# A change to a kernel

A Trainium2 kernel in raw Bass. Each change is traced through the code before it is run; then its result is given, and at the end why.

## The inputs

From the reference program:

~~~python
D_MODEL = 1024
BATCH = 1
SEQ = 512
DEPTH = 1
DEC_BATCH = 8
DEC_SEQ = 4
PAST_LEN = 1024
PAGE_SIZE = 128
HEAD_DIM = 64
CONV_CH = D_MODEL // 4
WINDOWS = (128, 512, 2048)
DILATIONS = (1, 4, 16)
N_DIL_GROUPS = len(WINDOWS)
HEADS_PER_GROUP = (D_MODEL - CONV_CH) // (N_DIL_GROUPS * HEAD_DIM)
N_ATTN_HEADS = N_DIL_GROUPS * HEADS_PER_GROUP
ATTN_WIDTH = N_ATTN_HEADS * HEAD_DIM
N_STEPS = WINDOWS[0] // DILATIONS[0]
N_KEYS = N_STEPS + 1
BLK = 128
CONV_K = 3
N_BUCKETS = 32
MAX_DISTANCE = WINDOWS[-1]
N_EXPERTS = 64
TOP_K = 8
N_ROUTE_GROUPS = 8
TOPK_GROUPS = 4
D_EXPERT = D_MODEL // 4
ROUTED_SCALE = 2.5
MOE_CHUNK = 512
RMS_EPS = 1e-6
N_PROJ = 3 * ATTN_WIDTH + 3 * CONV_CH
kernel_name = 'hymba_dilated_swa_shortconv_moe_step'
~~~

The reference program's inputs, by name, type and shape:

~~~text
x_prompt: float32 [1, 512, 1024]
x_sample: float32 [8, 4, 1024]
c_prompt: float32 [1, 1024]
c_sample: float32 [8, 1024]
cache_k_w128: float32 [1, 8, 128, 4, 64]
cache_v_w128: float32 [1, 8, 128, 4, 64]
cache_k_w512: float32 [1, 8, 512, 4, 64]
cache_v_w512: float32 [1, 8, 512, 4, 64]
cache_k_w2048: float32 [1, 8, 1024, 4, 64]
cache_v_w2048: float32 [1, 8, 1024, 4, 64]
state_conv: float32 [1, 8, 2, 256]
rel_bias: float32 [32, 12]
norm1_g: float32 [1, 1024]
norm2_g: float32 [1, 1024]
w_ada: float32 [1, 1024, 6144]
b_ada: float32 [1, 6144]
w_in: float32 [1, 1024, 3072]
q_norm_g: float32 [1, 64]
k_norm_g: float32 [1, 64]
conv_w: float32 [1, 3, 256]
w_o: float32 [1, 1024, 1024]
w_router: float32 [1, 1024, 64]
b_router: float32 [1, 64]
w_gate_e: float32 [1, 64, 1024, 256]
w_up_e: float32 [1, 64, 1024, 256]
w_down_e: float32 [1, 64, 256, 1024]
w_gate_s: float32 [1, 1024, 256]
w_up_s: float32 [1, 1024, 256]
w_down_s: float32 [1, 256, 1024]
~~~

## The kernel

This version passes the check below. Parts that the changes do not touch are left out, as marked.

~~~python
from contextlib import ExitStack
import numpy as np
import concourse.bass as bass
from concourse import mybir
F32 = mybir.dt.float32
BF16 = mybir.dt.bfloat16
I32 = mybir.dt.int32
ALU = mybir.AluOpType
ACT = mybir.ActivationFunctionType
AX = mybir.AxisListType.X
P = 128
D = 1024
KD = D // P
SEQ = 512
DIL = 4
PT_ = SEQ // DIL
B = 8
T = 4
NS = B * T
NTOK = SEQ + NS
TILES = 5
SAMPLE = 4
ORDER = [4, 0, 1, 2, 3]
G = 3
H = 4
DH = 64
GW = H * DH
AW = G * GW
CC = 256
NE = 64
FE = 256
NPROJ = 3 * AW + 3 * CC
WB = (128, 512, 1024)
DILS = (1, 4, 16)
STEPS = 128
NEG = -1.0e30
EPS = 1e-6
SEC = 6 * D
ADA_W = 256
ADA_N = SEC // ADA_W
ADA_1 = 2 * D // ADA_W
PJ_W = 384
WO_W = (384, 384, 256)
RING = 3
KB = 3
VB = 7
SLOT = KD * PJ_W
NVEC = 9
VL = 2 * P
KEYS = (128, 128, 64)
SEG = tuple(k + NS for k in KEYS)
SOFF = (0, SEG[0], SEG[0] + SEG[1])
SW = sum(SEG)
HROW = D + NE
TR = NTOK + P
ET = 2
MAXT = NE + NTOK * 8 // P + ET
def bucket(dist):
    if dist < 16:
        return dist
    large = 16 + int(np.float32(np.log(np.float32(dist) / np.float32(16))) / np.float32(np.log(2048 / 16))
                     * np.float32(16))
    return min(large, 31)
CST = {}
# ... lines 65 to 69 left out
CSTW = _off
def constants():
    c = np.zeros((P, CSTW), np.float32)
    def put(name, a):
        o, w = CST[name]
        c[:, o:o + w] = a
# ... lines 76 to 142 left out
KSEG = (((0, 0, 256), (1, 256, 384)), ((1, 0, 128), (2, 128, 384)))
def row_writes():
    out, total, sample_q = [], [0, 0, 0], 0
    for z in range(20):
        sample = ORDER[z % 5] == SAMPLE
        if z < 10:
            sample_q += 16 * sample
            out.append(("q", sample_q) if sample else (None, 0))
        else:
            total[z % 3] += 16 if sample else 32
            out.append((z % 3, total[z % 3]))
    return out, total
KN_OUT, KOUT = row_writes()
YB = (0, 1, 4, 5)
def ring_items():
    items = [("ada", i) for i in range(ADA_1)]
    for c in range(NPROJ // PJ_W):
        items += [("proj", c), ("ada", ADA_1 + 2 * c), ("ada", ADA_1 + 2 * c + 1)]
    items += [("wo", 0), ("wo", 1), ("wo", 2), ("sgate", 0), ("sup", 0), ("sdown", 0)]
    return items
def build(nc, a, out):
    (y_p, y_s, kp0, vp0, kp1, vp1, kp2, vp2, conv_p, ks0, vs0, ks1, vs1, ks2, vs2, conv_s) = out
    k_prompt, v_prompt, k_sample, v_sample = (kp0, kp1, kp2), (vp0, vp1, vp2), (ks0, ks1, ks2), (vs0, vs1, vs2)
    k_cache = (a["cache_k_w128"], a["cache_k_w512"], a["cache_k_w2048"])
    v_cache = (a["cache_v_w128"], a["cache_v_w512"], a["cache_v_w2048"])
    mods_d = nc.dram_tensor("mods_d", [1 + B, SEC], F32, kind="Internal").ap()
    new_d = nc.dram_tensor("new_d", [3, NS, AW], F32, kind="Internal").ap()
    bias_d = nc.dram_tensor("bias_d", [G * H, NVEC * VL], F32, kind="Internal").ap()
    h2_d = nc.dram_tensor("h2_d", [TR, HROW], F32, kind="Internal").ap()
    y_d = nc.dram_tensor("y_d", [TR, D], F32, kind="Internal").ap()
# ... lines 173 to 179 left out
    with ExitStack() as ctx:
        mem = ctx.enter_context(nc.sbuf_tensor("mem", [P, 53100], F32))
        top = [0]
        def take(n):
            top[0] += n
            assert top[0] <= 53100, top[0]
            return top[0] - n
        def at(off, *dims, parts=P):
            n = int(np.prod(dims))
            v = mem[0:parts, off:off + n]
            if len(dims) == 2:
                v = v.rearrange("p (a b) -> p a b", a=dims[0])
            elif len(dims) == 3:
                v = v.rearrange("p (a b c) -> p a b c", a=dims[0], b=dims[1])
            return v
        def tensor(*dims, parts=P):
            return at(take(int(np.prod(dims))), *dims, parts=parts)
        def sem(name):
            return ctx.enter_context(nc.semaphore(name))
# ... lines 199 to 207 left out
        ring = [at(m_ring + SLOT * i, SLOT) for i in range(RING)]
# ... lines 209 to 238 left out
        cst = tensor(CSTW)
        def const(name, parts=P, w=None):
            o, width = CST[name]
            return cst[0:parts, o:o + (w or width)]
        cT = tensor(KD * (1 + B))
# ... lines 244 to 267 left out
        RW = TILES * NE
# ... lines 269 to 295 left out
        pb = [ctx.enter_context(nc.psum_tensor(f"pb{i}", [P, 512], F32)) for i in range(8)]
        s_cst, s_oh, s_in, s_x = sem("s_cst"), sem("s_oh"), sem("s_in"), sem("s_x")
        s_ring = [sem(f"s_ring{i}") for i in range(RING)]
# ... lines 299 to 301 left out
        s_ada, s_mrow, s_each = sem("s_ada"), sem("s_mrow"), sem("s_each")
# ... lines 303 to 321 left out
        s_caches, s_newrows = sem("s_caches"), sem("s_newrows")
# ... lines 323 to 332 left out
                             "s_dn", "s_ya", "s_yd", "s_ixs", "s_sca"))
        s_ga = [sem(f"s_ga{i}") for i in range(ET)]
        s_wgu = [sem(f"s_wgu{i}") for i in range(ET)]
        s_wdn = [sem(f"s_wdn{i}") for i in range(ET)]
        s_lrow, s_all, s_yf, s_fin, s_yout = sem("s_lrow"), sem("s_all"), [sem(f"s_yf{i}") for i in range(TILES)], sem("s_fin"), sem("s_yout")
        block = ctx.enter_context(nc.Block())
        items = ring_items()
        def scale_of(i):
            return {1: "norm1_g", 4: "norm2_g"}.get(ADA_W * i // D)
        landed = []
        for n, (kind, i) in enumerate(items):
            dmas = 1 if kind != "ada" else 3 if scale_of(i) else 2
            landed.append((landed[n - RING] if n >= RING else 0) + 16 * dmas)
        def ada_row(n, q):
            return ring[n % RING][0:1 + B, KD * ADA_W + ADA_W * q:KD * ADA_W + ADA_W * (q + 1)]
        copies = []
        for caches, dsts in ((k_cache, k_sample), (v_cache, v_sample)):
            for g in range(G):
                per = (B, 2, 1)[g]
                for b in range(0, B, per):
                    copies.append((dsts[g][0, b:b + per].rearrange("b w h d -> b (w h d)")[:, 0:(WB[g] - T) * GW],
                                   caches[g][0, b:b + per].rearrange("b w h d -> b (w h d)")[:, T * GW:]))
        def ring_uses(kind, i):
            return items.index((kind, i))
        def tok(j):
            return slice(P * j, P * j + (NS if j == SAMPLE else P))
        def nt(j):
            return NS if j == SAMPLE else P
        def sc_row(n):
            return n // B, n % B
        def evac_count(z):
            return (s_pjq, z + 1) if z < 20 else (s_pjv, z - 19) if z < 34 else (s_cmul, z - 33)
        @block.sync
        def _(eng):
            eng.dma_start(cst[:], a["k_cst"]).then_inc(s_cst, 16)
            eng.dma_start(crow[0:1, :], a["c_prompt"]).then_inc(s_in, 16)
            eng.dma_start(crow[1:1 + B, :], a["c_sample"]).then_inc(s_in, 16)
            eng.dma_start(rows19[0:16, :], a["state_conv"].rearrange("z b j c -> (z b j) c")).then_inc(s_in, 16)
            eng.dma_start(rows19[16:19, :], a["conv_w"].rearrange("z j c -> (z j) c")).then_inc(s_in, 16)
            for n, (kind, i) in enumerate(items):
                if n >= RING:
                    k0, i0 = items[n - RING]
                    if k0 == "ada":
                        eng.wait_ge(s_mrow, i0 + 1)
                    elif k0 == "proj":
                        eng.wait_ge(s_pj, 5 * (i0 + 1) if i0 < 6 else 30 + 3 * (i0 - 5))
                    else:
                        eng.wait_ge(s_wo, 5 * (i0 + 1))
                slot = ring[n % RING]
                if kind == "ada":
                    dst = slot[:, 0:KD * ADA_W].rearrange("p (k n) -> p k n", k=KD)
                    src = w_ada[:, :, ADA_W * i:ADA_W * (i + 1)]
                    cols = [a["b_ada"][:, ADA_W * i:ADA_W * (i + 1)]]
                    if scale_of(i):
                        c0 = ADA_W * i % D
                        cols.append(a[scale_of(i)][:, c0:c0 + ADA_W])
                    for q, col in enumerate(cols):
                        eng.dma_start(ada_row(n, q), col.to_broadcast([1 + B, ADA_W])).then_inc(s_ring[n % RING], 16)
                elif kind == "proj":
                    dst = slot.rearrange("p (k n) -> p k n", k=KD)
                    src = w_in[:, :, PJ_W * i:PJ_W * (i + 1)]
                elif kind == "wo":
                    dst = slot[:, 0:KD * WO_W[i]].rearrange("p (k n) -> p k n", k=KD)
                    src = w_o[:, :, sum(WO_W[:i]):sum(WO_W[:i + 1])]
                elif kind == "sdown":
                    dst = slot[:, 0:2 * D].rearrange("p (k n) -> p k n", k=2)
                    src = a["w_down_s"].rearrange("z (k p) n -> p (z k) n", p=P)
                else:
                    dst = slot[:, 0:KD * FE].rearrange("p (k n) -> p k n", k=KD)
                    src = a["w_gate_s" if kind == "sgate" else "w_up_s"].rearrange("z (k p) n -> p (z k) n", p=P)
                eng.dma_start(dst, src).then_inc(s_ring[n % RING], 16)
                if n == RING:
                    for r in range(DIL):
                        eng.dma_start(x_t[:, r, :], xp[r]).then_inc(s_x, 16)
                    eng.dma_start(x_t[0:NS, SAMPLE, :], xs).then_inc(s_x, 16)
            eng.wait_ge(s_pjv, 10)
            for r in range(DIL):
                for g in range(G):
                    skip = max(0, SEQ - WB[g]) // DIL
                    dst = v_prompt[g].rearrange("z y (l r) h d -> (z y r) l (h d)", r=DIL)[r]
                    eng.dma_start(dst, v_r[skip:P, r, GW * g:GW * (g + 1)]).then_inc(s_vout, 16)
            eng.dma_start(new_d[2], v_r[0:NS, SAMPLE, :]).then_inc(s_vout, 16)
            for i in range(3):
# ... lines 416 to 430 left out
            def weights(s, e, i):
                eng.wait_ge(s_up, ET * i + s + 1)
                for q, name in ((0, "w_gate_e"), (1, "w_up_e")):
                    eng.dma_start(wgu[s][:, q], a[name][0, bass.ds(e, 1)].rearrange("e (k p) f -> p (e k) f", p=P)
                                  ).then_inc(s_wgu[s], 16)
                eng.wait_ge(s_dn, 2 * (ET * i + s + 1))
                eng.dma_start(wdn[s], a["w_down_e"][0, bass.ds(e, 1)].rearrange("e (k p) n -> p (e k) n", p=P)
                              ).then_inc(s_wdn[s], 16)
# ... lines 439 to 453 left out
            for j, tt in enumerate(ORDER):
                eng.wait_ge(s_fin, j + 1)
                eng.dma_start(ys if tt == SAMPLE else yp[tt], yf[tt][0:nt(tt), :]).then_inc(s_yout, 16)
            eng.wait_ge(s_caches, 16 * len(copies))
            eng.wait_ge(s_newrows, 16 * 6)
            eng.wait_ge(s_yout, 16 * TILES)
        @block.gpsimd
        def _(eng):
# ... lines 462 to 466 left out
            eng.dma_start(relb[0:32, :], a["rel_bias"]).then_inc(s_oh, 16)
            eng.dma_start(gq[:], a["q_norm_g"].to_broadcast([P, DH])).then_inc(s_small, 16)
            eng.dma_start(gk[:], a["k_norm_g"].to_broadcast([P, DH])).then_inc(s_small, 16)
            eng.dma_start(br[:], a["b_router"].to_broadcast([P, NE])).then_inc(s_small, 16)
            eng.wait_ge(s_bev, 5)
            eng.dma_start(bias_d, bv[:]).then_inc(s_bvw, 16)
            def mod_out(i):
                eng.wait_ge(s_mrow, i + 1)
                eng.dma_start(mods_d[:, ADA_W * i:ADA_W * (i + 1)], mrow[:, i % 4, :]).then_inc(s_modw[i % 4], 16)
            def bcast(dst, sec, sample):
                src = mods_d[1:1 + B, D * sec:D * (sec + 1)] if sample else mods_d[0:1, D * sec:D * (sec + 1)]
                if sample:
                    for t in range(T):
                        yield dst[t:NS:T, :], src
                else:
                    yield dst, src.to_broadcast([P, D])
# ... lines 483 to 503 left out
            def bias_table(h):
                for g, v0, nv in ((0, 0, 7), (1, 7, 1), (2, 8, 1)):
                    src = bass.AP(tensor=bias_d.tensor, offset=((g * H + h) * NVEC + v0) * VL,
                                  ap=[[1, P], [VL, nv], [1, P]])
                    eng.dma_start(tb[h % 2][:, v0:v0 + nv, :], src).then_inc(s_tb[h % 2], 16)
            bias_table(0)
            bias_table(1)
            def values(n):
                g, b = sc_row(n)
                if n >= VB:
                    eng.wait_ge(s_spv, n - VB + 1)
                w = KEYS[g]
                rows = v_cache[g][0, b].rearrange("(l r) h d -> l (r h d)", r=DILS[g])
                eng.dma_start(v_buf[n % VB][0:w, 0:(GW if g == 0 else D)], rows[0:w, 0:(GW if g == 0 else D)]
                              ).then_inc(s_vb[n % VB], 16)
# ... lines 519 to 530 left out
            for i in range(4):
                eng.wait_ge(s_modw[i], 16 * ((ADA_N - ADA_1) // 4))
            for s in (1, 0):
                for i, sec in ((0, 2), (1, 4), (2, 3)):
                    for dst, src in bcast(m2[s][i], sec, s == 1):
                        eng.dma_start(dst, src).then_inc(s_m2, 16)
            eng.dma_start(wr[:], a["w_router"].rearrange("z (k p) e -> p (z k) e", p=P)).then_inc(s_wr, 16)
            eng.wait_ge(s_add, 16)
# ... lines 539 to 544 left out
            for s in range(2):
                for dst, src in bcast(g2[s], 5, s == 1):
                    eng.dma_start(dst, src).then_inc(s_g2, 16)
            eng.wait_ge(s_zw, 16)
            for i in range(2):
# ... lines 550 to 556 left out
            def gather(s, t):
                eng.wait_ge(s_ix, gathers)
                eng.reg_add(gathers, gathers, 1)
                eng.wait_ge(s_meta, 1)
                eng.indirect_dma_start(out=xg[s][:], out_offset=None, in_=h2_d,
                                       in_offset=bass.IndirectOffsetOnAxis(ap=ix[s][:, 0:1], axis=0)
                                       ).then_inc(s_ga[s], 16)
# ... lines 564 to 567 left out
            with eng.Fori(0, groups) as i:
                for s in range(ET):
# ... lines 570 to 579 left out
                    eng.indirect_dma_start(out=y_d, out_offset=bass.IndirectOffsetOnAxis(ap=ixs[s][:, 0:1], axis=0),
                                           in_=yo[s][:], in_offset=None, compute_op=ALU.add).then_inc(s_sca, 16)
            eng.wait_ge(s_sca, 16 * ET * groups + 16)
            for s in range(ET):
# ... lines 584 to 586 left out
        def _(eng):
            eng.wait_ge(s_in, 16 * 4)
            eng.activation(csig[:], crow[:], ACT.Sigmoid).then_inc(s_csig, 1)
            eng.wait_ge(s_cT, 2)
            eng.activation(cT[:], pb[6][:, 0:72], ACT.Copy).then_inc(s_smallT, 1)
            eng.activation(t19[:].rearrange("p a b -> p (a b)"), pb[6][:, 192:230], ACT.Copy).then_inc(s_smallT, 1)
            for i in range(ADA_1):
# ... lines 594 to 624 left out
            def qk_out(z):
                c, tt = z // 5, ORDER[z % 5]
                n = nt(tt)
                eng.wait_ge(s_qkp, z + 1)
                dst = (qT, kT)[c // 2][:, 3 * (c % 2):3 * (c % 2) + 3, tok(tt)]
                eng.activation(dst, pb[2 + z % 2][:, 0:3 * n].rearrange("p (k n) -> p k n", k=3),
                               ACT.Copy).then_inc(s_qk, 1)
                if tt == SAMPLE:
                    eng.dma_start(new_d[c // 2, :, PJ_W * (c % 2):PJ_W * (c % 2 + 1)], kn[z % 3][0:NS, :]
                                  ).then_inc(s_qout if c < 2 else s_kout[z % 3], 16)
                elif c >= 2:
                    for g, lo, hi in KSEG[c % 2]:
                        skip = max(0, SEQ - WB[g]) // DIL
                        base = PJ_W * (c % 2) - GW * g
                        dst = k_prompt[g].rearrange("z y (l r) h d -> (z y r) l (h d)", r=DIL)[tt]
                        eng.dma_start(dst[:, base + lo:base + hi], kn[z % 3][skip:P, lo:hi]
                                      ).then_inc(s_kout[z % 3], 16)
            for c in range(8):
                for j, tt in enumerate(ORDER if c < 6 else range(3)):
                    n = nt(tt)
                    z = 5 * c + j if c < 6 else 30 + 3 * (c - 6) + j
                    if z < 20:
                        eng.wait_ge(s_pj, z + 1)
                        if z >= 2:
                            eng.wait_ge(s_var, z - 1)
                        eng.activation(sq[z % 2][0:n, :], pb[z % 2][0:n, 0:PJ_W], ACT.Square).then_inc(s_sq, 1)
                        eng.wait_ge(s_var, z + 1)
                        eng.activation(ssq[z % 2][0:n, :], ssq[z % 2][0:n, :], ACT.Sqrt).then_inc(s_sd, 1)
# ... lines 653 to 656 left out
                    elif z < 34:
                        eng.wait_ge(s_pj, z + 1)
                        dst = (uT, gT)[(z - 30) // 2][:, z % 2, :]
                        eng.activation(dst[:, 0:SEQ], pb[z % 2][:, :], ACT.Copy)
                        eng.activation(dst[:, SEQ:NTOK], pb[2 + z % 2][:, 0:NS], ACT.Copy).then_inc(s_pjv, 1)
                    if 1 <= z <= 20:
                        if z == 1:
                            eng.wait_ge(s_bvw, 16)
                        qk_out(z - 1)
                    if 2 <= z < 2 + len(copies):
                        eng.dma_start(*copies[z - 2]).then_inc(s_caches, 16)
            eng.wait_ge(s_snew, 1)
            for o in range(2):
                eng.activation(stn[:].rearrange("p g (e o n) -> p o g e n", e=2, o=2)[:, o],
                               pb[6 + o][0:NS, 0:2 * NS * G].rearrange("p (g e n) -> p g e n", g=G, e=2),
                               ACT.Copy).then_inc(s_snT, 1)
            eng.wait_ge(s_csT, 1)
            eng.activation(cso[:], pb[5][0:18, 0:CC], ACT.Copy).then_inc(s_cso, 1)
            eng.wait_ge(s_cso, 1)
            eng.dma_start(conv_p.rearrange("z y j c -> (z y j) c"), cso[0:2, :]).then_inc(s_cout, 16)
            eng.dma_start(conv_s.rearrange("z b j c -> (z b j) c"), cso[2:18, :]).then_inc(s_cout, 16)
            eng.wait_ge(s_smx, 1)
            eng.activation(sp[:], sp[:], ACT.Exp, bias=snm, accum_out=szs).then_inc(s_sex, 1)
            for u in range(18):
                if u < 16:
                    eng.wait_ge(s_mx, u + 1)
                    i = u % 2
                    eng.activation(sc_t[i][:], sc_t[i][:], ACT.Exp, bias=nmx[:, i:i + 1],
                                   accum_out=zs[:, i:i + 1]).then_inc(s_ex, 1)
                if u >= 2:
                    h, r = (u - 2) // 4, (u - 2) % 4
# ... lines 688 to 723 left out
            def sigmoid(j):
                tt = ORDER[j]
                eng.wait_ge(s_lg, j + 1)
                eng.activation(r_sc[0:nt(tt), NE * tt:NE * (tt + 1)], pb[4 + j % 2][0:nt(tt), 0:NE], ACT.Sigmoid
                               ).then_inc(s_sc, 1)
# ... lines 729 to 754 left out
            def x_evac(s, t):
                eng.wait_ge(s_tp, 2 * t + 1)
                eng.activation(xT[s][:, 0:4, :], pb[4][:, :].rearrange("p (k n) -> p k n", k=4), ACT.Copy
                               ).then_inc(s_xa, 1)
# ... lines 759 to 774 left out
        @block.tensor
        def _(eng):
            ident, flip = const("ident"), const("flip")
            def turn(dst, src, parts):
                return eng.transpose(dst, src, ident[0:parts, 0:parts])
            def ring_in(n):
                eng.wait_ge(s_ring[n % RING], landed[n])
            eng.wait_ge(s_cst, 16)
            eng.wait_ge(s_cs, 1)
            for k in range(KD):
                last = turn(pb[6][:, 9 * k:9 * k + 9], csig[:, P * k:P * (k + 1)], 9)
            last.then_inc(s_cT, 1)
            turn(pb[6][:, 192:211], rows19[:, 0:P], 19)
            turn(pb[6][:, 211:230], rows19[:, P:CC], 19).then_inc(s_cT, 1)
            def ada(i):
                n = ring_uses("ada", i)
                ring_in(n)
                w = ring[n % RING][:, 0:KD * ADA_W].rearrange("p (k n) -> p k n", k=KD)
                if i >= 2:
                    eng.wait_ge(s_mrow, i - 1)
                for k in range(KD):
                    mm = eng.matmul(pb[4 + i % 2][0:1 + B, 0:ADA_W], lhsT=cT[:, 9 * k:9 * k + 9], rhs=w[:, k, :],
                                    start=(k == 0), stop=(k == KD - 1))
                mm.then_inc(s_ada, 1)
            def to_tokens(i):
                eng.wait_ge(s_mrow, i + 1)
                if i >= 2:
                    eng.wait_ge(s_m1, i - 1)
                each = const("each", parts=1 + B)
                eng.matmul(pb[6 + i % 2][:, 0:ADA_W], lhsT=each[:, 0:P], rhs=mrow[:, i % 4, :], start=True, stop=True)
                eng.matmul(pb[6 + i % 2][0:NS, ADA_W:2 * ADA_W], lhsT=each[:, P:P + NS], rhs=mrow[:, i % 4, :],
                           start=True, stop=True).then_inc(s_each, 1)
            eng.wait_ge(s_smallT, 2)
# ... lines 808 to 824 left out
            eng.wait_ge(s_bev, 9)
            eng.wait_ge(s_m1, ADA_1)
            for g in range(G):
                for t in range(T):
# ... lines 829 to 841 left out
            def qk_turn(z):
                tt = ORDER[z % 5]
                n = nt(tt)
                eng.wait_ge(s_kn, z + 1)
                if z >= 2:
                    eng.wait_ge(s_qk, z - 1)
                for m in range(3):
                    to, rows = pb[2 + z % 2][:, n * m:n * (m + 1)], kn[z % 3][0:n, P * m:P * (m + 1)]
                    if z < 10 and tt != SAMPLE:
                        last = eng.matmul(to, lhsT=rows, rhs=flip, start=True, stop=True)
                    else:
                        last = turn(to, rows, n)
                last.then_inc(s_qkp, 1)
            eng.wait_ge(s_hT, 2 * TILES)
            for c in range(8):
                n = ring_uses("proj", c)
                ring_in(n)
                w = ring[n % RING].rearrange("p (k n) -> p k n", k=KD)
                for j, tt in enumerate(ORDER if c < 6 else range(3)):
                    z = 5 * c + j if c < 6 else 30 + 3 * (c - 6) + j
                    if z >= 2:
                        eng.wait_ge(*evac_count(z - 2))
                    if c < 6:
                        for k in range(KD):
                            mm = eng.matmul(pb[z % 2][0:nt(tt), 0:PJ_W], lhsT=hT[:, k, tok(tt)], rhs=w[:, k, :],
                                            start=(k == 0), stop=(k == KD - 1))
                    else:
# ... lines 869 to 873 left out
                                            rhs=hT[:, k, SEQ:NTOK], start=(k == 0), stop=(k == KD - 1))
                    mm.then_inc(s_pj, 1)
                    if 1 <= z <= 20:
                        qk_turn(z - 1)
                    if z == 29:
                        eng.wait_ge(s_qk, 20)
                ada(ADA_1 + 2 * c)
                ada(ADA_1 + 2 * c + 1)
            eng.wait_ge(s_mrow, ADA_N)
            for h in (0, 2, 1, 3):
                for g in range(G):
                    hb, q = DH * (h % 2), 2 * g + h // 2
                    c0 = 2 * NS * g + NS * (h // 2)
                    mm = eng.matmul(pb[6 + h % 2][0:NS, c0:c0 + NS], lhsT=kT[hb:hb + DH, q, SEQ:NTOK],
# ... lines 888 to 976 left out
            eng.wait_ge(s_sO, 2)
            eng.wait_ge(s_conv, 4)
            eng.wait_ge(s_add, 16)
            for o in range(3):
                n = ring_uses("wo", o)
                ring_in(n)
                w = ring[n % RING][:, 0:KD * WO_W[o]].rearrange("p (k n) -> p k n", k=KD)
                for j, tt in enumerate(ORDER):
                    u = 5 * o + j
                    if u >= 2:
                        eng.wait_ge(s_wg, u - 1)
                    for k in range(KD):
                        mm = eng.matmul(pb[u % 2][0:nt(tt), 0:WO_W[o]], lhsT=catT[:, k, tok(tt)], rhs=w[:, k, :],
                                        start=(k == 0), stop=(k == KD - 1))
                    mm.then_inc(s_wo, 1)
            eng.wait_ge(s_wr, 16)
            def router(j):
                tt = ORDER[j]
                eng.wait_ge(s_h2T, 2 * j + 2)
                if j >= 2:
                    eng.wait_ge(s_sc, j - 1)
                for k in range(KD):
                    mm = eng.matmul(pb[4 + j % 2][0:nt(tt), 0:NE], lhsT=h2T[:, k, tok(tt)], rhs=wr[:, k, :],
                                    start=(k == 0), stop=(k == KD - 1))
                mm.then_inc(s_lg, 1)
# ... lines 1002 to 1019 left out
            def ranks():
                eng.wait_ge(s_M, 1)
                eng.wait_ge(s_hs, 1)
                for k in range(TILES):
                    for j in range(k + 1):
                        eng.matmul(pb[3][:, NE * k:NE * (k + 1)], lhsT=upper if j == k else ones,
                                   rhs=r_m[:, NE * j:NE * (j + 1)], start=(j == 0), stop=(j == k))
                for j in range(TILES):
                    mm = eng.matmul(pb[3][:, RW:RW + NE], lhsT=ones, rhs=r_m[:, NE * j:NE * (j + 1)],
                                    start=(j == 0), stop=(j == TILES - 1))
                mm.then_inc(s_rank, 1)
            for f in range(2):
                if f:
                    ranks()
                    eng.wait_ge(s_sc, TILES)
                for q, n in ((0, n_g), (1, n_u)):
                    if f and q:
                        eng.wait_ge(s_ecol, 1)
                        turn(pb[3][0:1, RW:RW + P], ecol[:], P).then_inc(s_eT, 1)
                    w = ring[n % RING][:, 0:KD * FE].rearrange("p (k n) -> p k n", k=KD)
                    for k in range(KD):
                        eng.matmul(pb[4 * f + q][:, :], lhsT=w[:, k, P * f:P * (f + 1)], rhs=h2T[:, k, 0:SEQ],
                                   start=(k == 0), stop=(k == KD - 1))
                    for k in range(KD):
                        mm = eng.matmul(pb[4 * f + q + 2][:, 0:NS], lhsT=w[:, k, P * f:P * (f + 1)],
                                        rhs=h2T[:, k, SEQ:NTOK], start=(k == 0), stop=(k == KD - 1))
                    mm.then_inc(s_su, 1)
            for s in range(ET):
                eng.nop().then_inc(s_up, 1)
                eng.nop().then_inc(s_dn, 1)
                eng.nop().then_inc(s_dn, 1)
            ring_in(n_d)
            wd = ring[n_d % RING][:, 0:2 * D].rearrange("p (k n) -> p k n", k=2)
            eng.wait_ge(s_hs, 2)
            def shared_down(u):
                tt, half = ORDER[u // 2], u % 2
                if u >= 4:
                    eng.wait_ge(s_ysh, u - 3)
                for f in range(2):
                    mm = eng.matmul(pb[YB[u % 4]][0:nt(tt), :], lhsT=hs[:, f, tok(tt)], rhs=wd[:, f, 512 * half:512 * half + 512],
                                    start=(f == 0), stop=(f == 1))
                mm.then_inc(s_sd_, 1)
            eng.wait_ge(s_meta, 1)
            groups = eng.value_load(meta[0:1, P:P + 1], min_val=1, max_val=P // ET - 1)
            def slots(s, t):
                eng.wait_ge(s_oneh, t + 1)
                for k in range(TILES):
                    mm = eng.matmul(pb[6][:, 0:3], lhsT=oneh[s][:, k, :], rhs=slotb[:, 3 * k:3 * k + 3],
                                    start=(k == 0), stop=(k == TILES - 1))
                mm.then_inc(s_im, 1)
# ... lines 1070 to 1077 left out
            def x_turn(s, t, uses):
                eng.wait_ge(s_ga[s], 16 * uses)
                for k in range(KD):
                    mm = turn(pb[4 + k // 4][:, P * (k % 4):P * (k % 4 + 1)], xg[s][:, P * k:P * (k + 1)], P)
                    if k % 4 == 3:
                        mm.then_inc(s_tp, 1)
# ... lines 1084 to 1109 left out
        def _(eng):
            links = [0]
            def link(ins):
                links[0] += 1
                ins.then_inc(s_link, 1)
                eng.wait_ge(s_link, links[0])
# ... lines 1116 to 1121 left out
            for m in range(2):
                link(eng.tensor_copy(upS[:, m, :, 0:2], t19[:, m, 0:16].rearrange("p (b j) -> p b j", j=2)))
            eng.wait_ge(s_small, 48)
            link(eng.tensor_scalar(gq[:], gq[:], DH ** -0.5, None, ALU.mult))
            def ada_evac(i):
                n = ring_uses("ada", i)
                eng.wait_ge(s_ada, i + 1)
                if 4 <= i < ADA_1 + 4:
                    eng.wait_ge(s_each, i - 3)
                elif i >= 4:
                    eng.wait_ge(s_modw[i % 4], 16 * ((i - ADA_1) // 4))
                dst = mrow[:, i % 4, :]
                add = eng.tensor_tensor(dst, pb[4 + i % 2][0:1 + B, 0:ADA_W], ada_row(n, 0), ALU.add)
                if scale_of(i):
                    link(add)
                    add = eng.scalar_tensor_tensor(out=dst, in0=dst, scalar=1.0, in1=ada_row(n, 1), op0=ALU.add,
                                                   op1=ALU.mult)
                add.then_inc(s_mrow, 1)
            for i in range(ADA_1):
                ada_evac(i)
            eng.wait_ge(s_ss1, TILES)
            eng.tensor_scalar(ss1, ss1, 1.0 / D, EPS, ALU.mult, ALU.add).then_inc(s_var1, 1)
            eng.wait_ge(s_sd1, 1)
            link(eng.reciprocal(rs1, rs1))
            eng.wait_ge(s_m1, ADA_1)
            for j, tt in enumerate(ORDER):
                n, s = nt(tt), int(tt == SAMPLE)
# ... lines 1149 to 1157 left out
            def score(n):
                g, b = sc_row(n)
                w = KEYS[g]
                eng.wait_ge(s_kq[n % KB], 32 * (n // KB + 1))
                if n:
                    eng.wait_ge(s_sco, n)
                kk = k_buf[n % KB][0:w, 0:GW].unsqueeze(1).to_broadcast([w, T, GW]) if g == 0 else \
                    k_buf[n % KB][0:w, :].rearrange("p (t n) -> p t n", t=T)
                link(eng.tensor_tensor(prod[0:w, :].rearrange("p (t n) -> p t n", t=T), kk,
                                       q_buf[n % KB][0:w, :].rearrange("p (t n) -> p t n", t=T), ALU.mult))
                eng.tensor_reduce(st[0:w, g, :].rearrange("p (h b t) -> p b t h", h=H, b=B)[:, b],
                                  prod[0:w, :].rearrange("p (t h d) -> p t h d", t=T, h=H), AX, ALU.add
                                  ).then_inc(s_sco, 1)
            scored = 0
            for c in range(8):
# ... lines 1173 to 1205 left out
                        eng.tensor_tensor(upS[:, m, :, 2:2 + T], pb[2 + z % 2][:, 0:NS].rearrange("p (b t) -> p b t", t=T),
                                          uT[:, m, SEQ:NTOK].rearrange("p (b t) -> p b t", t=T), ALU.mult
                                          ).then_inc(s_cmul, 1)
                    if 10 <= z < 34:
                        score(scored)
                        scored += 1
                ada_evac(ADA_1 + 2 * c)
                ada_evac(ADA_1 + 2 * c + 1)
            assert scored == G * B
            eng.wait_ge(s_cmul, 2)
            for m in range(2):
                link(eng.tensor_copy(csx[:, m, 0:2], upP[:, m, SEQ:SEQ + 2]))
                eng.tensor_copy(csx[:, m, 2:18].rearrange("p (b j) -> p b j", j=2), upS[:, m, :, T:T + 2]
                                ).then_inc(s_csx, 1)
# ... lines 1220 to 1244 left out
            link(eng.reciprocal(srz, szs))
            eng.tensor_scalar(sp[:], sp[:], srz, None, ALU.mult).then_inc(s_sP, 1)
            def norm(u):
                i = u % 2
                eng.wait_ge(s_ex, u + 1)
                link(eng.reciprocal(rz[:, i:i + 1], zs[:, i:i + 1]))
                eng.tensor_scalar(sc_t[i][:], sc_t[i][:], rz[:, i:i + 1], None, ALU.mult).then_inc(s_P, 1)
            for u in range(16):
                h, r, i = u // 4, u % 4, u % 2
# ... lines 1254 to 1270 left out
            def inverse_rms(j):
                tt = ORDER[j]
                n = nt(tt)
                eng.wait_ge(s_ss2, j + 1)
                eng.tensor_scalar(ss2[0:n, tt:tt + 1], ss2[0:n, tt:tt + 1], 1.0 / D, EPS, ALU.mult, ALU.add
                                  ).then_inc(s_var2, 1)
                eng.wait_ge(s_sd2, j + 1)
                link(eng.reciprocal(rs2[0:n, tt:tt + 1], rs2[0:n, tt:tt + 1]))
            def second_norm(j):
                tt = ORDER[j]
                n, s = nt(tt), int(tt == SAMPLE)
                if j >= 2:
                    eng.wait_ge(s_h2p, 2 * j - 2)
                    eng.wait_ge(s_h2w[j % 2], 16 * (j // 2))
                link(eng.scalar_tensor_tensor(out=h2_row[j % 2][0:n, :], in0=x_t[0:n, tt, :], scalar=rs2[0:n, tt:tt + 1],
                                              in1=m2[s][1][0:n, :], op0=ALU.mult, op1=ALU.mult))
                eng.tensor_tensor(h2_row[j % 2][0:n, :], h2_row[j % 2][0:n, :], m2[s][2][0:n, :], ALU.add
                                  ).then_inc(s_h2, 1)
# ... lines 1289 to 1309 left out
            link(eng.tensor_copy(slotb[:, 0:15], const("slot")[:, 0:15]))
            eng.wait_ge(s_sc, TILES)
            def r3(v):
                return v.rearrange("p (k n) -> p k n", k=TILES)
# ... lines 1314 to 1322 left out
            def r4(v):
                return v.rearrange("p (k g h) -> p k g h", k=TILES, g=8)
# ... lines 1325 to 1342 left out
            def shared_mul(f):
                eng.wait_ge(s_su, 2 * f + 2)
                eng.wait_ge(s_sg, f + 1)
                eng.tensor_tensor(hs[:, f, 0:SEQ], pb[4 * f + 1][:, :], sg[:, f, 0:SEQ], ALU.mult)
                eng.tensor_tensor(hs[:, f, SEQ:NTOK], pb[4 * f + 3][:, 0:NS], sg[:, f, SEQ:NTOK], ALU.mult
                                  ).then_inc(s_hs, 1)
# ... lines 1349 to 1380 left out
            def one_hot(s, t):
                e = eng.value_load(meta[0:1, bass.ds(t, 1)], min_val=0, max_val=NE - 1)
                for k in range(TILES):
                    last = eng.tensor_scalar(oneh[s][:, k, :], const("iota"), r_pos[:, bass.ds(e + NE * k, 1)],
                                             const("negt")[:, bass.ds(t, 1)], ALU.subtract, ALU.is_equal)
                last.then_inc(s_oneh, 1)
            def rows(s, t):
                eng.wait_ge(s_im, t + 1)
                link_rows(eng.tensor_scalar(imt[:, 0:1], pb[6][:, 2:3], const("negdummy"), const("dummy"), ALU.mult,
                                            ALU.add), 2 * t + 1)
                link_rows(eng.tensor_tensor(imt[:, 1:2], imt[:, 0:1], pb[6][:, 0:1], ALU.add), 2 * t + 2)
                eng.tensor_tensor(ix[s], imt[:, 1:2], pb[6][:, 1:2], ALU.add).then_inc(s_ix, 1)
            def link_rows(ins, count):
                ins.then_inc(s_lrow, 1)
                eng.wait_ge(s_lrow, count)
            def x_evac(s, t, uses):
                eng.wait_ge(s_tp, 2 * t + 2)
                eng.tensor_copy(xT[s][:, 4:8, :], pb[5][:, :].rearrange("p (k n) -> p k n", k=4)).then_inc(s_xd, 1)
                e = eng.value_load(meta[0:1, bass.ds(t, 1)], min_val=0, max_val=NE - 1)
                eng.wait_ge(s_ga[s], 16 * uses)
                if not isinstance(t, int):
                    eng.wait_ge(s_ya, t)
                eng.tensor_copy(gcol[s], xg[s][:, bass.ds(e + D, 1)]).then_inc(s_gc, 1)
# ... lines 1404 to 1414 left out
            with eng.Fori(0, groups) as i:
                for s in range(ET):
# ... lines 1417 to 1425 left out
                    eng.wait_ge(s_dn, 2 * ET + 2 * t + 2)
                    eng.tensor_scalar(yo[s][:, 512:D], pb[3][:, :], gcol[s], None, ALU.mult).then_inc(s_yd, 1)
                    eng.wait_ge(s_sca, 16 * t + 16)
                    eng.tensor_copy(ixs[1 - s], ix[1 - s]).then_inc(s_ixs, 1)
# ... lines 1430 to 1435 left out
_OUTS = ([(1, SEQ, D), (B, T, D)] + [(1, 1, min(w, SEQ), H, DH) for w in (128, 128, 512, 512, 2048, 2048)]
         + [(1, 1, 2, CC)] + [(1, B, min(w, 1024), H, DH) for w in (128, 128, 512, 512, 2048, 2048)]
         + [(1, B, 2, CC)])
def kernel(**inputs):
# ... lines 1440 to 1446 left out
    for n, x in arrays.items():
        feeds[f"in_{n}"] = x
        aps[n] = nc.dram_tensor(f"in_{n}", x.shape, mybir.dt.from_np(x.dtype), kind="ExternalInput").ap()
    outs = [nc.dram_tensor(f"out_{i}", s, F32, kind="ExternalOutput").ap() for i, s in enumerate(_OUTS)]
# ... lines 1451 to 1454 left out
~~~

## The check

Each version is built for the chip and then run in the instruction-level simulator with its race detector on. The run must end, and the outputs must be finite and agree with the reference within bounds. A version can fail by a data race, a semaphore race, a deadlock, NaN or inf, wrong values, a read of memory that it has not written, or a refusal by the build. The simulator fills memory that was never written with NaN and refuses most reads of bytes that still belong to an earlier tile.

## Change 1, to the kernel above

~~~diff
--- before.py
+++ after.py
@@ -156,10 +156,19 @@
 YB = (0, 1, 4, 5)
 def ring_items():
     items = [("ada", i) for i in range(ADA_1)]
-    for c in range(NPROJ // PJ_W):
-        items += [("proj", c), ("ada", ADA_1 + 2 * c), ("ada", ADA_1 + 2 * c + 1)]
+    slots = [i % RING for i in range(ADA_1)]
+    chunks = NPROJ // PJ_W
+    items += [("proj", 0)]
+    slots += [0]
+    for c in range(chunks):
+        if c + 1 < chunks:
+            items += [("proj", c + 1)]
+            slots += [(c + 1) % 2]
+        items += [("ada", ADA_1 + 2 * c), ("ada", ADA_1 + 2 * c + 1)]
+        slots += [2, 2]
     items += [("wo", 0), ("wo", 1), ("wo", 2), ("sgate", 0), ("sup", 0), ("sdown", 0)]
-    return items
+    slots += [0, 1, 2, 0, 1, 2]
+    return items, slots
 def build(nc, a, out):
     (y_p, y_s, kp0, vp0, kp1, vp1, kp2, vp2, conv_p, ks0, vs0, ks1, vs1, ks2, vs2, conv_s) = out
     k_prompt, v_prompt, k_sample, v_sample = (kp0, kp1, kp2), (vp0, vp1, vp2), (ks0, ks1, ks2), (vs0, vs1, vs2)
@@ -336,15 +345,20 @@
         s_wdn = [sem(f"s_wdn{i}") for i in range(ET)]
         s_lrow, s_all, s_yf, s_fin, s_yout = sem("s_lrow"), sem("s_all"), [sem(f"s_yf{i}") for i in range(TILES)], sem("s_fin"), sem("s_yout")
         block = ctx.enter_context(nc.Block())
-        items = ring_items()
+        items, slots_of = ring_items()
         def scale_of(i):
             return {1: "norm1_g", 4: "norm2_g"}.get(ADA_W * i // D)
+        def previous_in_slot(n):
+            same = [m for m in range(n) if slots_of[m] == slots_of[n]]
+            return same[-1] if same else None
         landed = []
         for n, (kind, i) in enumerate(items):
             dmas = 1 if kind != "ada" else 3 if scale_of(i) else 2
-            landed.append((landed[n - RING] if n >= RING else 0) + 16 * dmas)
+            before = previous_in_slot(n)
+            landed.append((0 if before is None else landed[before]) + 16 * dmas)
+        early_copies = [2, 4, 6, 8, 34, 35]
         def ada_row(n, q):
-            return ring[n % RING][0:1 + B, KD * ADA_W + ADA_W * q:KD * ADA_W + ADA_W * (q + 1)]
+            return ring[slots_of[n]][0:1 + B, KD * ADA_W + ADA_W * q:KD * ADA_W + ADA_W * (q + 1)]
         copies = []
         for caches, dsts in ((k_cache, k_sample), (v_cache, v_sample)):
             for g in range(G):
@@ -354,6 +368,8 @@
                                    caches[g][0, b:b + per].rearrange("b w h d -> b (w h d)")[:, T * GW:]))
         def ring_uses(kind, i):
             return items.index((kind, i))
+        def ada_after(c):
+            return (1, 3) if c < 6 else (0, 1)
         def tok(j):
             return slice(P * j, P * j + (NS if j == SAMPLE else P))
         def nt(j):
@@ -370,15 +386,15 @@
             eng.dma_start(rows19[0:16, :], a["state_conv"].rearrange("z b j c -> (z b j) c")).then_inc(s_in, 16)
             eng.dma_start(rows19[16:19, :], a["conv_w"].rearrange("z j c -> (z j) c")).then_inc(s_in, 16)
             for n, (kind, i) in enumerate(items):
-                if n >= RING:
-                    k0, i0 = items[n - RING]
+                if previous_in_slot(n) is not None:
+                    k0, i0 = items[previous_in_slot(n)]
                     if k0 == "ada":
                         eng.wait_ge(s_mrow, i0 + 1)
                     elif k0 == "proj":
                         eng.wait_ge(s_pj, 5 * (i0 + 1) if i0 < 6 else 30 + 3 * (i0 - 5))
                     else:
                         eng.wait_ge(s_wo, 5 * (i0 + 1))
-                slot = ring[n % RING]
+                slot = ring[slots_of[n]]
                 if kind == "ada":
                     dst = slot[:, 0:KD * ADA_W].rearrange("p (k n) -> p k n", k=KD)
                     src = w_ada[:, :, ADA_W * i:ADA_W * (i + 1)]
@@ -387,7 +403,7 @@
                         c0 = ADA_W * i % D
                         cols.append(a[scale_of(i)][:, c0:c0 + ADA_W])
                     for q, col in enumerate(cols):
-                        eng.dma_start(ada_row(n, q), col.to_broadcast([1 + B, ADA_W])).then_inc(s_ring[n % RING], 16)
+                        eng.dma_start(ada_row(n, q), col.to_broadcast([1 + B, ADA_W])).then_inc(s_ring[slots_of[n]], 16)
                 elif kind == "proj":
                     dst = slot.rearrange("p (k n) -> p k n", k=KD)
                     src = w_in[:, :, PJ_W * i:PJ_W * (i + 1)]
@@ -400,7 +416,7 @@
                 else:
                     dst = slot[:, 0:KD * FE].rearrange("p (k n) -> p k n", k=KD)
                     src = a["w_gate_s" if kind == "sgate" else "w_up_s"].rearrange("z (k p) n -> p (z k) n", p=P)
-                eng.dma_start(dst, src).then_inc(s_ring[n % RING], 16)
+                eng.dma_start(dst, src).then_inc(s_ring[slots_of[n]], 16)
                 if n == RING:
                     for r in range(DIL):
                         eng.dma_start(x_t[:, r, :], xp[r]).then_inc(s_x, 16)
@@ -663,8 +679,8 @@
                         if z == 1:
                             eng.wait_ge(s_bvw, 16)
                         qk_out(z - 1)
-                    if 2 <= z < 2 + len(copies):
-                        eng.dma_start(*copies[z - 2]).then_inc(s_caches, 16)
+                    if z in early_copies:
+                        eng.dma_start(*copies[early_copies.index(z)]).then_inc(s_caches, 16)
             eng.wait_ge(s_snew, 1)
             for o in range(2):
                 eng.activation(stn[:].rearrange("p g (e o n) -> p o g e n", e=2, o=2)[:, o],
@@ -678,6 +694,8 @@
             eng.wait_ge(s_smx, 1)
             eng.activation(sp[:], sp[:], ACT.Exp, bias=snm, accum_out=szs).then_inc(s_sex, 1)
             for u in range(18):
+                if u < len(copies) - len(early_copies):
+                    eng.dma_start(*copies[len(early_copies) + u]).then_inc(s_caches, 16)
                 if u < 16:
                     eng.wait_ge(s_mx, u + 1)
                     i = u % 2
@@ -778,7 +796,7 @@
             def turn(dst, src, parts):
                 return eng.transpose(dst, src, ident[0:parts, 0:parts])
             def ring_in(n):
-                eng.wait_ge(s_ring[n % RING], landed[n])
+                eng.wait_ge(s_ring[slots_of[n]], landed[n])
             eng.wait_ge(s_cst, 16)
             eng.wait_ge(s_cs, 1)
             for k in range(KD):
@@ -789,13 +807,15 @@
             def ada(i):
                 n = ring_uses("ada", i)
                 ring_in(n)
-                w = ring[n % RING][:, 0:KD * ADA_W].rearrange("p (k n) -> p k n", k=KD)
+                w = ring[slots_of[n]][:, 0:KD * ADA_W].rearrange("p (k n) -> p k n", k=KD)
                 if i >= 2:
                     eng.wait_ge(s_mrow, i - 1)
                 for k in range(KD):
-                    mm = eng.matmul(pb[4 + i % 2][0:1 + B, 0:ADA_W], lhsT=cT[:, 9 * k:9 * k + 9], rhs=w[:, k, :],
-                                    start=(k == 0), stop=(k == KD - 1))
-                mm.then_inc(s_ada, 1)
+                    q = 32 * (k % 4)
+                    mm = eng.matmul(pb[4 + i % 2][q:q + 1 + B, 0:ADA_W], lhsT=cT[:, 9 * k:9 * k + 9], rhs=w[:, k, :],
+                                    start=(k < 4), stop=(k >= KD - 4))
+                    if k >= KD - 4:
+                        mm.then_inc(s_ada, 1)
             def to_tokens(i):
                 eng.wait_ge(s_mrow, i + 1)
                 if i >= 2:
@@ -856,7 +876,7 @@
             for c in range(8):
                 n = ring_uses("proj", c)
                 ring_in(n)
-                w = ring[n % RING].rearrange("p (k n) -> p k n", k=KD)
+                w = ring[slots_of[n]].rearrange("p (k n) -> p k n", k=KD)
                 for j, tt in enumerate(ORDER if c < 6 else range(3)):
                     z = 5 * c + j if c < 6 else 30 + 3 * (c - 6) + j
                     if z >= 2:
@@ -877,8 +897,8 @@
                         qk_turn(z - 1)
                     if z == 29:
                         eng.wait_ge(s_qk, 20)
-                ada(ADA_1 + 2 * c)
-                ada(ADA_1 + 2 * c + 1)
+                    if j in ada_after(c):
+                        ada(ADA_1 + 2 * c + ada_after(c).index(j))
             eng.wait_ge(s_mrow, ADA_N)
             for h in (0, 2, 1, 3):
                 for g in range(G):
@@ -980,7 +1000,7 @@
             for o in range(3):
                 n = ring_uses("wo", o)
                 ring_in(n)
-                w = ring[n % RING][:, 0:KD * WO_W[o]].rearrange("p (k n) -> p k n", k=KD)
+                w = ring[slots_of[n]][:, 0:KD * WO_W[o]].rearrange("p (k n) -> p k n", k=KD)
                 for j, tt in enumerate(ORDER):
                     u = 5 * o + j
                     if u >= 2:
@@ -1036,7 +1056,7 @@
                     if f and q:
                         eng.wait_ge(s_ecol, 1)
                         turn(pb[3][0:1, RW:RW + P], ecol[:], P).then_inc(s_eT, 1)
-                    w = ring[n % RING][:, 0:KD * FE].rearrange("p (k n) -> p k n", k=KD)
+                    w = ring[slots_of[n]][:, 0:KD * FE].rearrange("p (k n) -> p k n", k=KD)
                     for k in range(KD):
                         eng.matmul(pb[4 * f + q][:, :], lhsT=w[:, k, P * f:P * (f + 1)], rhs=h2T[:, k, 0:SEQ],
                                    start=(k == 0), stop=(k == KD - 1))
@@ -1049,7 +1069,7 @@
                 eng.nop().then_inc(s_dn, 1)
                 eng.nop().then_inc(s_dn, 1)
             ring_in(n_d)
-            wd = ring[n_d % RING][:, 0:2 * D].rearrange("p (k n) -> p k n", k=2)
+            wd = ring[slots_of[n_d]][:, 0:2 * D].rearrange("p (k n) -> p k n", k=2)
             eng.wait_ge(s_hs, 2)
             def shared_down(u):
                 tt, half = ORDER[u // 2], u % 2
@@ -1125,13 +1145,16 @@
             link(eng.tensor_scalar(gq[:], gq[:], DH ** -0.5, None, ALU.mult))
             def ada_evac(i):
                 n = ring_uses("ada", i)
-                eng.wait_ge(s_ada, i + 1)
+                eng.wait_ge(s_ada, 4 * (i + 1))
                 if 4 <= i < ADA_1 + 4:
                     eng.wait_ge(s_each, i - 3)
                 elif i >= 4:
                     eng.wait_ge(s_modw[i % 4], 16 * ((i - ADA_1) // 4))
                 dst = mrow[:, i % 4, :]
                 add = eng.tensor_tensor(dst, pb[4 + i % 2][0:1 + B, 0:ADA_W], ada_row(n, 0), ALU.add)
+                for q in (32, 64, 96):
+                    link(add)
+                    add = eng.tensor_tensor(dst, pb[4 + i % 2][q:q + 1 + B, 0:ADA_W], dst, ALU.add)
                 if scale_of(i):
                     link(add)
                     add = eng.scalar_tensor_tensor(out=dst, in0=dst, scalar=1.0, in1=ada_row(n, 1), op0=ALU.add,
@@ -1209,8 +1232,8 @@
                     if 10 <= z < 34:
                         score(scored)
                         scored += 1
-                ada_evac(ADA_1 + 2 * c)
-                ada_evac(ADA_1 + 2 * c + 1)
+                    if j - 1 in ada_after(c):
+                        ada_evac(ADA_1 + 2 * c + ada_after(c).index(j - 1))
             assert scored == G * B
             eng.wait_ge(s_cmul, 2)
             for m in range(2):
~~~

### Trace

1. The diff, in order.
 - `ring_items` returns items and an explicit slot list: proj chunks in slots 0/1, later ada blocks in slot 2, the tail in 0,1,2,0,1,2.
 - `previous_in_slot`, `landed`, `ada_row`: indexed by `slots_of`. New `early_copies = [2, 4, 6, 8, 34, 35]` and `ada_after(c)`.
 - Sync loop: the wait goes by the previous item in the slot; `slot` and `s_ring` use `slots_of`.
 - ACT queue: cache copies move from `2 <= z < 2 + len(copies)` to `early_copies`, with the rest in `for u in range(18)` (`s_caches`).
 - PE: `ring_in` and its views use `slots_of`; `ada` spreads 8 matmuls over four quadrants of `pb[4 + i % 2]`, with 4 increments of `s_ada`; `ada` calls move inside the j loop.
 - DVE: `ada_evac` waits for 4(i+1) and adds four quadrants through `link`; the calls move inside the j loop.

2. Slots. ADA_1 = 2*1024/256 = 8, ADA_N = 24, chunks = 3072/384 = 8. Items 0..7 are ada0..7 in slots 0,1,2,0,1,2,0,1; item 8 is proj0 in slot 0, item 9 proj1 in slot 1, items 10 and 11 ada8 and ada9 in slot 2, item 12 proj2 in slot 0. At the end ada22 and ada23 are in slot 2, then come six tail items; both lists gain an entry each time, so they have equal length (38). Item 3 is still ada3, so the `n == RING` loads of `x_t` keep their place.

3. Is a slot overwritten while in use? proj0 waits `s_mrow` 7 (ada6), proj1 waits 8 (ada7), ada8 waits 6 (ada5), ada9 waits 9 (ada8). proj2 waits `s_pj` 5 (proj0). wo0 follows proj6 (slot 0): 30 + 3*(6-5) = 33, meaning z=32 finished. wo1 follows proj7: 36. wo2 follows ada23: `s_mrow` 24. sgate, sup and sdown wait `s_wo` 5, 10 and 15. Each wait names completion of the last reader; `s_mrow` follows the DVE read of `ada_row` as well as the matmuls. Closed by `k0, i0 = items[previous_in_slot(n)]`. The layout in lines 199 to 238 is left out, so any overlay upon ring slots cannot be judged.

4. Are the `s_ring` totals unambiguous? `landed` accumulates per slot. A new load in a slot starts only after the former item was consumed, and its consumption required the former total, so DMAs of two items never share an open count. Closed.

5. Does the single ada slot deadlock against the interleaving? Chunk 0 on PE: z=0; z=1, qk_turn(0), ada8; z=2, qk_turn(1); z=3, qk_turn(2), ada9; z=4. ada9's load needs `s_mrow` 9, made by `ada_evac(8)`, which DVE runs at j=2 (`j - 1 in ada_after(c)`) after z=2's work. That needs `s_pj` 3, and PE supplied it before ada9. `ada_evac(9)` comes at j=4, after z=4, and PE reaches z=4 once ada9 is done. Sync then passes proj2 (`s_pj` 5) and ada10 (`s_mrow` 10), both met.
 Chunk 6: z=30, ada20, z=31, ada21, z=32. DVE evacuates 20 at j=1, then 21 at j=2. Chunk 7 has the same form with 22 and 23. No cycle in the printed lines. `ada_evac(12)` now stands after three scores instead of five and waits `s_modw[0]` 16 from `mod_out(8)`; the GpSimd issue order (lines 483 to 503 and 519 to 530) is left out, so that part stays open.

6. PSUM accumulation. k=0..3 start at partitions 0, 32, 64 and 96 with M=9; k=4..7 add to the same four. Does the start at q=32 clear q=0? The Trainium skill's PSUM page gives the cleared region as one bank times the quadrants written, so the four groups are independent. Each quadrant gets one start and one later stop. Output starts 0/32/64/96 are column tile positions. Legal.

7. Counting `s_ada`: k=4..7 each add one, so four per ada; `ada_evac(i)` waits 4(i+1), which needs all four last matmuls of block i. Bank reuse: ada(i) waits `s_mrow` i-1, which is block i-2's last add. No collision between DVE reads and PE writes from these instructions. Closed.

8. DVE adds: in0 in PSUM at q, in1 and out are `dst` in SBUF at partition 0. There is one PSUM input and one SBUF input, so neither the two-PSUM-inputs limit nor the two-SBUF-quadrants hazard applies. Each add is linked before the next reads `dst`; the last takes `s_mrow`, or a link and then the scale instruction. Values are the same sum over k. Closed.

9. Copies, count. The list: per = (8, 2, 1) for g = 0, 1, 2 with B = 8, so 1 + 4 + 8 = 13 for k and 13 for v: `len(copies)` = 26. The old loop issued at z = 2..27, 26 DMAs, matching the final wait exactly.

10. Is every copy still issued? z runs 0..35: 30 for c < 6, then 33..35 for c = 7. So z = 2, 4, 6, 8, 34 and 35 all occur, giving copies 0..5. The remainder: `if u < len(copies) - len(early_copies):` gives u < 20, but the loop is `for u in range(18):`. For u=0 it issues copies[6], for u=9 copies[15], for u=17 copies[23]. There is no u=18 or u=19. copies[24] and copies[25], the v rows of group 2 for b = 6 and 7, are never started.

11. Who waits? `eng.wait_ge(s_caches, 16 * len(copies))` at the end of the sync queue asks for 416. Issued DMAs: 6 + 18 = 24, so `s_caches` stops at 384. Could a left-out line add 32? The old printed loop alone supplied all 26 copies, and the diff touches no other line that names `s_caches`; a hidden extra increment would have made the old final wait passable before all copies landed. Sync therefore stays at 384 < 416 on any schedule.

12. Remaining neighbours: inside the u loop the DMA is issued before `eng.wait_ge(s_mx, u + 1)` and reads input caches, writing output rows that no other copy touches; no new overlap arises. The other final waits, on `s_newrows` and `s_yout`, come after the blocked wait.

13. Weighing. The slot order, the quadrant sums and the interleaved evacuation close on printed lines, except for the GpSimd order and the ring layout. The missing two copies are certain: the final sync wait needs 416 and can get only 384. The forecast is that the run never ends, with two cache outputs also left unwritten but not reached by the comparison.

Verdict before the run: it deadlocks (chance of passing: 3 in 100).

### Result

The version deadlocked.

~~~text
DeadlockException: Deadlock detected!
simulate(): machine quiescent with 5 timeline(s) still parked — deadlock:
  The program has branches, so an instruction said to be still to come may never run.
  Core 0: SP is stuck at I-346 (EventSemaphore, just after kernel.py:472): s_caches (Sem191) is 384 and must be >= 416. Everything found on this core that adds to it has run; ACT I-1105 (DMACopy, kernel.py:698) is the last in program order.
  Core 0: DVE is stuck at I-4680 (EventSemaphore, just after kernel.py:1458): barrier_Pool_Activation_PE_DVE_SP_release (Sem97) is 0 and must be >= 1. PL I-4685 (EventSemaphore) would add 4, but comes 1 instruction after I-4684, where PL is stuck.
  Core 0: PE is stuck at I-4678 (EventSemaphore): barrier_Pool_Activation_PE_DVE_SP_release (Sem97) is 0 and must be >= 1. PL I-4685 (EventSemaphore) would add 4, but comes 1 instruction after I-4684, where PL is stuck.
  Core 0: PL is stuck at I-4684 (EventSemaphore): barrier_Pool_Activation_PE_DVE_SP_gather (Sem96) is 3 and must be >= 4. SP I-4681 (Drain, just after kernel.py:472) would add 1, but comes 2 instructions after I-346, where SP is stuck.
  Core 0: ACT is stuck at I-4676 (EventSemaphore): barrier_Pool_Activation_PE_DVE_SP_release (Sem97) is 0 and must be >= 1. PL I-4685 (EventSemaphore) would add 4, but comes 1 instruction after I-4684, where PL is stuck.
~~~

## Trying a fix

Step 11 found this fault, with the count in step 10: SP is stuck at I-346 because `s_caches` is 384 and must be >= 416. The four other parked queues only follow SP at the closing barrier. A repair has to start copies[24] and copies[25] and leave the wait at 416.

~~~diff
--- before.py
+++ after.py
@@ -695,6 +695,6 @@
             eng.activation(sp[:], sp[:], ACT.Exp, bias=snm, accum_out=szs).then_inc(s_sex, 1)
             for u in range(18):
-                if u < len(copies) - len(early_copies):
-                    eng.dma_start(*copies[len(early_copies) + u]).then_inc(s_caches, 16)
+                for late in copies[len(early_copies) + u::18]:
+                    eng.dma_start(*late).then_inc(s_caches, 16)
                 if u < 16:
                     eng.wait_ge(s_mx, u + 1)
~~~

The slice starts at 6 + u with step 18, so u=0 issues copies 6 and 24, u=1 issues 7 and 25, and each later u issues one. That is 20 late and 6 early copies, 416 in all, each issued once. The added DMAs write rows that no other copy touches. The deadlocked run already got every other queue to the closing barrier, so the remaining risk is mainly a value error that the output comparison had not yet reached. Chance of passing: 92 in 100.

The patched version passed the check.

By the count above, the slice `copies[len(early_copies) + u::18]` starts every remaining copy once, and the result fits it: the run ends and the outputs agree. It was not run on a chip. The patch cures the fault: the wait keeps its count and the missing rows are now written. It gives up nothing of the change, and adds one DMA each at u=0 and u=1. The printed lines show no other place to mend.

## Why change 1 failed

The deciding rule comes from the code: a wait must not ask for more than the issued DMAs add. Before the change one loop, under `if 2 <= z < 2 + len(copies):`, issued the whole list at values that z takes, so its length and the wait agreed. A chip would be harmed too, since SP would wait for ever for increments that no instruction makes (not run on a chip).

The trace in hindsight. Steps 9 to 11 decided it, and their counts hold. One phrase is false, in step 13: "two cache outputs also left unwritten". The missing entries are the rows b = 6 and 7 of one output, `vs2`, as step 10 had it. Step 5 left open the wait of `ada_evac(12)` on `s_modw`, and step 3 the ring overlay, both behind left-out lines. In the failing run SP reached its last waits and the others the barrier, so no earlier deadlock occurred in the simulator. The patched version passed, which settles both doubts for the check, not for a chip.

To carry over. When a change splits one list of DMAs between an explicit schedule and a fixed-length loop, add the two counts and compare them with the total that the final semaphore wait asks for.
